# A change to a kernel

A Trainium2 kernel in raw Bass. Each change is traced through the code before it is run; then its result is given, and at the end why.

## The inputs

From the reference program:

~~~python
D_MODEL = 1024
BATCH = 1
SEQ = 1024
DEPTH = 2
N_META = 16
N_MIXERS = 2
N_ATTN_LAYERS = (DEPTH + N_MIXERS - 1) // N_MIXERS
N_REC_LAYERS = DEPTH // N_MIXERS
HEAD_DIM = 128
N_Q_HEADS = D_MODEL // HEAD_DIM
N_KV_HEADS = 2
GROUP = N_Q_HEADS // N_KV_HEADS
ATTN_IN = (N_Q_HEADS + 2 * N_KV_HEADS) * HEAD_DIM
WINDOW = 128
ATTN_BLOCK = 128
ROPE_THETA = 10000.0
REC_HEAD_DIM = 128
N_REC_HEADS = D_MODEL // REC_HEAD_DIM
REC_IN = 5 * D_MODEL
REC_CHUNK = 64
D_FF = 4 * D_MODEL
EPS = 1e-6
kernel_name = "hybrid_swa_hgrn2_meta_encoder"
_drawn_inputs = setup_inputs
def setup_inputs(seed: int = 0) -> dict:
    key = jax.random.key(seed)
    ks = jax.random.split(key, 16)
    nrm = lambda k, shape, scale: jax.random.normal(k, shape, jnp.float32) * scale
    return {
        "x": nrm(ks[0], (BATCH, SEQ, D_MODEL), 1.0),
        "meta_tokens": nrm(ks[1], (N_META, D_MODEL), 1.0),
        "mix_norm_w": 1.0 + nrm(ks[2], (DEPTH, D_MODEL), 0.02),
        "mlp_norm_w": 1.0 + nrm(ks[3], (DEPTH, D_MODEL), 0.02),
        "attn_w_in": nrm(ks[4], (N_ATTN_LAYERS, D_MODEL, ATTN_IN), D_MODEL ** -0.5),
        "attn_w_out": nrm(ks[5], (N_ATTN_LAYERS, N_Q_HEADS * HEAD_DIM, D_MODEL), (N_Q_HEADS * HEAD_DIM) ** -0.5),
        "attn_q_norm_w": 1.0 + nrm(ks[6], (N_ATTN_LAYERS, HEAD_DIM), 0.02),
        "attn_k_norm_w": 1.0 + nrm(ks[7], (N_ATTN_LAYERS, HEAD_DIM), 0.02),
        "attn_sink": nrm(ks[8], (N_ATTN_LAYERS, N_Q_HEADS), 0.5),
        "rec_w_in": nrm(ks[9], (N_REC_LAYERS, D_MODEL, REC_IN), D_MODEL ** -0.5),
        "rec_w_out": nrm(ks[10], (N_REC_LAYERS, D_MODEL, D_MODEL), D_MODEL ** -0.5),
        "rec_lb_fwd": nrm(ks[11], (DEPTH, D_MODEL), 0.5),
        "rec_lb_bwd": nrm(ks[12], (DEPTH, D_MODEL), 0.5),
        "rec_out_norm_w": 1.0 + nrm(ks[13], (N_REC_LAYERS, REC_HEAD_DIM), 0.02),
        "mlp_w_up": nrm(ks[14], (DEPTH, D_MODEL, D_FF), D_MODEL ** -0.5),
        "mlp_w_down": nrm(ks[15], (DEPTH, D_FF, D_MODEL), D_FF ** -0.5),
    }
def setup_inputs(seed=0):
    import zlib
    import numpy as np
    out = dict(_drawn_inputs(seed))
    spreads = {}
    factors = {'mix_norm_w': 4.807,
     'attn_q_norm_w': 8.0,
     'attn_k_norm_w': 8.0,
     'attn_sink': 8.0,
     'rec_lb_fwd': 5.987,
     'rec_lb_bwd': 5.963,
     'rec_out_norm_w': 20.901,
     'mlp_norm_w': 7.107}
    for name, (base, spread) in spreads.items():
        noise = np.random.default_rng([zlib.crc32(name.encode()), seed]).standard_normal(out[name].shape)
        drawn = base * np.exp(spread * noise) if base else spread * noise
        out[name] = __import__('jax').numpy.asarray(drawn.astype(out[name].dtype))
    for name, factor in factors.items():
        out[name] = (out[name] * factor).astype(out[name].dtype)
    return out
~~~

## The kernel

This version passes the check below. Parts that the changes do not touch are left out, as marked.

~~~python
from contextlib import ExitStack
import numpy as np
import concourse.bass as bass
from concourse import mybir
F32 = mybir.dt.float32
F32R = mybir.dt.float32r
U8 = mybir.dt.uint8
ALU = mybir.AluOpType
ACT = mybir.ActivationFunctionType
AX = mybir.AxisListType
P = 128
D = 1024
SEQ = 1024
META = 16
L = SEQ + META
KT = D // P
HEADS = 8
KV = 2
GROUP = HEADS // KV
FF = 4 * D
FF_GROUPS = FF // D
BLOCKS = SEQ // P
EPS = 1e-6
MASKED = -1e30
# ... lines 25 to 30 stand in the diff
QKV_TILES = HEADS + 2 * KV
OUT_TILES = KT
T_QKV = 0
T_ATT_OUT = T_QKV + QKV_TILES
T_MLP0 = T_ATT_OUT + OUT_TILES
MLP_TILES = FF_GROUPS * 2 * KT
T_REC = T_MLP0 + MLP_TILES
REC_TILES = HEADS * 5
T_REC_OUT = T_REC + REC_TILES
LATE_HEADS = 2
EARLY_HEADS = HEADS - LATE_HEADS
T_LATE = T_REC_OUT + OUT_TILES
T_MLP1 = T_LATE + LATE_HEADS
T_END = T_MLP1 + MLP_TILES
C_QKV = 0
C_ATT_OUT = C_QKV + 3 * QKV_TILES
# ... lines 47 to 49 left out
C_REC_OUT = C_REC + HEADS * HEAD_CHUNKS
# ... lines 51 to 54 left out
assert EARLY_LEFT == 2
REC_V, REC_Q, REC_G, REC_FF, REC_FB = range(5)
REC_PARTS = [(1, ALL_CHUNKS), (0, REAL_CHUNKS), (4, REAL_CHUNKS), (2, ALL_CHUNKS), (3, REAL_CHUNKS)]
def shape_constants():
    inv_freq = (np.float32(10000.0) ** (-np.arange(0, P, 2, dtype=np.float32) / np.float32(P))).astype(np.float32)
    ang = np.arange(L, dtype=np.float32)[None, :] * inv_freq[:, None]
    cos, sin = np.cos(ang).astype(np.float32), np.sin(ang).astype(np.float32)
    rope = np.stack([np.concatenate([cos, cos]), np.concatenate([-sin, sin])], axis=1)
    q, c = np.arange(P)[:, None], np.arange(P)[None, :]
    zero = np.zeros((P, P), np.float32)
    prev = np.where(c >= q, 0.0, MASKED)
    following = np.where(c <= q, 0.0, MASKED)
    interior = np.concatenate([zero[:, :META], prev, zero, following], axis=1)
    first = np.concatenate([zero[:, :META], zero, following], axis=1)
    k = np.arange(META + P)[None, :]
    of_meta = np.where((k < META) | (k - q <= P), 0.0, MASKED)
# ... lines 71 to 78 stand in the diff
def build_trunk(nc, x, meta_tokens, mix_norm_w, mlp_norm_w, attn_w_in, attn_w_out, attn_q_norm_w,
                attn_k_norm_w, attn_sink, rec_w_in, rec_w_out, rec_lb_fwd, rec_lb_bwd, rec_out_norm_w,
                mlp_w_up, mlp_w_down, rope, band, level, ident_dram, out):
    ctx = ExitStack()
    with ctx:
        ctx.enter_context(nc.allow_non_contiguous_dma("per-partition parameter columns"))
        plan = {"at": (nc.sbuf_base + 31) // 32 * 32}
        def region(nbytes):
            at = plan["at"]
            plan["at"] = at + (nbytes + 31) // 32 * 32
            assert plan["at"] <= nc.sbuf_usable_end, plan["at"]
            return at
        def at(name, shape, dt, offset):
            return nc.alloc_sbuf_tensor_at(name, shape, dt, offset=offset)
        W4 = 4
        ROW = L * W4
        reg_a = region(16 * ROW)
        reg_b = region(16 * ROW)
        reg_c = region(4 * ROW)
        h = at("h", [P, KT, L], F32, region(KT * ROW))
        w_raw = at("w_raw", [P, 2, KT, P], F32, region(2 * KT * P * W4))
        w_hi = at("w_hi", [P, 2, KT, P], F32R, region(2 * KT * P * W4))
        w_lo = at("w_lo", [P, 2, KT, P], F32R, region(2 * KT * P * W4))
# ... lines 102 to 108 stand in the diff
                n *= s
            return at(name, shape, dt, region(n * 4))
        norm_w = small("norm_w", [P, 4, KT])
        qk_gain = small("qk_gain", [P, 2, 2])
        sink = small("sink", [P, HEADS])
        neg_sink = small("neg_sink", [P, HEADS])
        eps = small("eps", [P, 1])
        q_inv = small("q_inv", [P, BLOCKS + 1, HEADS])
        out_gain = small("out_gain", [P, 1])
        lb_tab = small("lb_tab", [P, 2, 2, HEADS])
        lb_max = small("lb_max", [P, 2, HEADS])
        lb = small("lb", [P, 2, HEADS])
        lb_rest = small("lb_rest", [P, 2, HEADS])
        row_max = small("row_max", [P, GROUP])
        neg_max = small("neg_max", [P, 2, GROUP])
        den = small("den", [P, 2, GROUP])
        sink_exp = small("sink_exp", [P, 2, GROUP])
        rden = small("rden", [P, GROUP])
        block_decay = small("block_decay", [P, 2, BLOCKS])
        a_hi = at("a_hi", [P, KT, L], F32R, reg_a)
        a_lo = at("a_lo", [P, KT, L], F32R, reg_a + 8 * ROW)
        b_hi = at("b_hi", [P, KT, L], F32R, reg_b)
        b_lo = at("b_lo", [P, KT, L], F32R, reg_b + 8 * ROW)
        x_tm = at("x_tm", [P, BLOCKS, D], F32, reg_b)
        meta_tm = at("meta_tm", [META, D], F32, reg_b + 8 * D * W4)
        qT = at("qT", [P, HEADS, L], F32, reg_b)
        kT = at("kT", [P, KV, L], F32, reg_b + 8 * ROW)
        vT = at("vT", [P, KV, L], F32, reg_b + 10 * ROW)
        p_keys = at("p_keys", [P, 4, GROUP, P], F32, reg_b + 10 * ROW)
        raw = at("raw", [P, 2, L], F32, reg_b + 12 * ROW)
        swapped = at("swapped", [P, 2, L], F32, reg_b + 14 * ROW)
        v_tok = at("v_tok", [P, BLOCKS, KV * P], F32, reg_b + 12 * ROW)
        v_meta = at("v_meta", [META, KV * P], F32, reg_b + 14 * ROW)
        probs1 = at("probs1", [P, GROUP, 400], F32, reg_b + 14 * ROW + KV * P * W4)
        inv_rms = at("inv_rms", [P, L], F32, reg_c)
# ... lines 144 to 150 stand in the diff
        q_block = at("q_block", [P, GROUP, P], F32, reg_c + ROW + 2416 * W4)
        o_tok = at("o_tok", [P, GROUP, P], F32, scratch_at)
        hidden = at("hidden", [P, 2, 512], F32, reg_c + 2 * ROW)
        o_rec = at("o_rec", [P, HEADS, SEQ], F32, reg_a)
        rec_space = {"a": [reg_a + HEADS * SEQ * W4, reg_a + 16 * ROW], "c": [reg_c + ROW, reg_c + 4 * ROW]}
        def rec(where, name, shape, dt=F32):
            n = 4
            for s in shape[1:]:
                n *= s
            start, end = rec_space[where]
# ... lines 161 to 167 stand in the diff
        r_vtok = rec("a", "r_vtok", [P, BLOCKS, P])
        k_tok = rec("a", "k_tok", [P, BLOCKS, P])
        meta_key = rec("a", "meta_key", [P, META])
        meta_gate = rec("a", "meta_gate", [P, META])
        gates = rec("c", "gates", [P, L + SEQ])
        pair_w = rec("c", "pair_w", [P, BLOCKS, P])
        meta_tok = pair_w
# ... lines 175 to 180 stand in the diff
        work = ctx.enter_context(nc.psum_tensor("work", [P, 6, 512], F32))
        def sem(name):
            return ctx.enter_context(nc.semaphore(name))
        held = sem("held")
        raw_loaded = [sem("raw_loaded0"), sem("raw_loaded1")]
        w_hi_ready = sem("w_hi_ready")
        w_lo_ready = sem("w_lo_ready")
        w_used = sem("w_used")
        acc_done = sem("acc_done")
        acc_free = sem("acc_free")
        x_loaded = [sem(f"x_loaded{k}") for k in range(KT)]
        meta_loaded = sem("meta_loaded")
        ident_loaded = sem("ident_loaded")
        small_loaded = sem("small_loaded")
        first_norm_loaded = sem("first_norm_loaded")
# ... lines 196 to 239 left out
        r_act = sem("r_act")
        r_dve = sem("r_dve")
        head_done = sem("head_done")
# ... lines 243 to 249 left out
        def hold(eng, s, value):
            if isinstance(value, int) and value <= 0:
                return
            eng.wait_ge(s, value)
            if not isinstance(value, int):
                eng.sem_inc(held, 1)
        class Steps:
            def __init__(self, eng, s):
                self.eng, self.s, self.n, self.used = eng, s, 0, 0
            def __call__(self, ins):
                ins.then_inc(self.s, 1)
# ... lines 261 to 275 left out
        class QueryBlock:
            def __init__(self, unit, tiles_before, index, queries, col, key_col, keys, v_block, tiles, mask_col):
                self.unit = unit
                self.tiles_before = tiles_before
                self.index, self.queries, self.col = index, queries, col
                self.key_col, self.keys = key_col, keys
                self.v_block, self.tiles = v_block, tiles
                self.width = META + keys
                self.mask_col = mask_col
        META_QUERIES = QueryBlock(0, 2, BLOCKS, META, 0, META, P, 0, 2, 672)
        FIRST_BLOCK = QueryBlock(2, 6, 0, P, META, META, 2 * P, 0, 3, 400)
        LAST_BLOCK = QueryBlock(2 * BLOCKS, 60, BLOCKS - 1, P, META + (BLOCKS - 1) * P, META + (BLOCKS - 2) * P,
                                2 * P, BLOCKS - 2, 3, 0)
        def inner_block(n):
            return QueryBlock(n * 2 + 2, n * 8 + 4, n, P, n * P + META, n * P - (P - META), 3 * P, n - 1, 4, 0)
        def attention_steps(eng, do, step=None, per=0):
            def two(before, b, following):
                do((before, 1) if before else None, (b, 0), (b, 1), (following, 0) if following else None)
                do((b, 0), (b, 1), (following, 0) if following else None, (following, 1) if following else None)
            do(None, None, (META_QUERIES, 0), (META_QUERIES, 1))
            two(None, META_QUERIES, FIRST_BLOCK)
            two(META_QUERIES, FIRST_BLOCK, inner_block(1))
            with eng.Fori(1, BLOCKS - 2) as n:
                if step:
                    step.loop(n - 1, per)
                two(inner_block(n - 1), inner_block(n), inner_block(n + 1))
            if step:
                step.end(BLOCKS - 3, per)
            two(inner_block(BLOCKS - 3), inner_block(BLOCKS - 2), LAST_BLOCK)
            two(inner_block(BLOCKS - 2), LAST_BLOCK, None)
            do((LAST_BLOCK, 1), None, None, None)
# ... lines 307 to 319 stand in the diff
        def on_pe(eng, head, event):
            hold(eng, r_pe, head * PE_EVENTS + event + 1)
        def on_act(eng, head, event):
            hold(eng, r_act, head * ACT_EVENTS + event + 1)
        def on_dve(eng, head, event):
# ... lines 325 to 330 stand in the diff
            with eng.Fori(0, HEADS // 2 - 1) as i:
                if step:
                    step.loop(i, per)
                for j in range(2):
                    slots(i * 2 + j, i * 2 + (j + 1), i * 2 + (j + 2), j)
            if step:
                step.end(HEADS // 2 - 1, per)
            slots(HEADS - 2, HEADS - 1, None, 0)
        def pe_recurrence(pe, product, weights, first_product):
            mm, tr = nc.tensor.matmul, nc.tensor.transpose
            def blocks_of(bank, b, width=P):
                return work[:, bank + b // 4, b % 4 * P:b % 4 * P + width]
            def piece(head, k):
                if k == 0:
                    tr(work[0:META, 2, 0:P], meta_key[:], ident[:])
                    tr(work[0:META, 2, P:2 * P], r_v[:, 0:META], ident[:])
                    for b in range(BLOCKS):
                        m = tr(blocks_of(0, b), r_v[:, META + b * P:META + (b + 1) * P], ident[:])
                    m.then_inc(r_pe, 1)
                if k == 1:
                    on_act(pe, head, V_COPIED)
                    on_dve(pe, head, STARTED)
                    mm(work[:, 3, 0:P], meta_tok[0:META, 0], meta_tok[0:META, 1], start=True, stop=True)
                    for b in range(BLOCKS):
                        qs = r_q[:, b * P:(b + 1) * P]
                        mm(blocks_of(4, b), keys[:, 0, b * P:(b + 1) * P], qs, start=True, stop=False)
                        m = mm(blocks_of(4, b), keys[:, 1, b * P:(b + 1) * P], qs, start=False, stop=True)
# ... lines 358 to 368 stand in the diff
                                   half(queries[:, side], side, 1 << lv)[:, b], start=True, stop=True)
                    m.then_inc(r_pe, 1)
                if k == 8:
                    on_dve(pe, head, WIDENED + LEVELS - 1)
                    for b in range(BLOCKS - 1):
                        m = tr(blocks_of(2, b), keys[:, 0, b * P:(b + 1) * P], ident[:])
                    m.then_inc(r_pe, 1)
                if k == 9:
                    on_act(pe, head, KF_COPIED)
                    for b in range(BLOCKS - 1):
                        m = mm(blocks_of(4, b), k_tok[:, b], r_vtok[:, b], start=True, stop=True)
                    m.then_inc(r_pe, 1)
                    on_dve(pe, head, LEVELS_DONE)
                    for b in range(1, BLOCKS):
                        m = tr(blocks_of(0, b), keys[:, 1, b * P:(b + 1) * P], ident[:])
                    m.then_inc(r_pe, 1)
                if k == 10:
                    on_act(pe, head, KB_COPIED)
                    for b in range(1, BLOCKS):
                        m = mm(blocks_of(2, b), k_tok[:, b], r_vtok[:, b], start=True, stop=True)
                    m.then_inc(r_pe, 1)
                if k == 11:
                    on_dve(pe, head, SB_SCANNED)
                    for b in range(BLOCKS):
                        mm(blocks_of(4, b), r_vtok[:, b], pair_w[:, b], start=True, stop=False)
                        m = mm(blocks_of(4, b), states[:, 0, b], queries[:, 1, b * P:(b + 1) * P], start=False,
                               stop=b == BLOCKS - 1)
                        if b < BLOCKS - 1:
                            m = mm(blocks_of(4, b), states[:, 1, b], queries[:, 0, b * P:(b + 1) * P], start=False,
                                   stop=True)
                    m.then_inc(r_pe, 1)
            def sum_squares(head):
                on_act(pe, head, OUT_SQUARED)
                on_dve(pe, head, GATED)
                for j in range(2):
                    m = mm(work[:, 4 + j], ones[:], o_square[:, 4 * j:4 * j + 4].rearrange("p b t -> p (b t)"),
# ... lines 405 to 412 left out
            def slots(finished, head, proj, parity):
                early = 0
                for k in range(HEAD_CHUNKS):
                    if proj is not None:
# ... lines 417 to 420 left out
                        if head is None and k == 0:
# ... lines 422 to 429 left out
                    if k == 0 and finished is not None:
                        sum_squares(finished)
                    if head is not None:
                        piece(head, k)
                if proj is None:
# ... lines 435 to 438 left out
        def dve_recurrence(dve, step, product_done, add_to_h, rms_inverse):
            tt, ts, stt = nc.vector.tensor_tensor, nc.vector.tensor_scalar, nc.vector.scalar_tensor_tensor
            def widen(g_f, g_b, k_f, k_b, q_f, q_b, m, event):
                def sides(v):
                    return v.rearrange("p (n two m) -> p n two m", two=2, m=m)
                n = g_f.shape[1] // (2 * m)
                wide = [P, n, m]
                gf, gb = sides(g_f), sides(g_b)
                for v, side, g in ((k_f, 0, gf), (k_b, 1, gb), (q_f, 1, gf), (q_b, 0, gb)):
                    if v is not None:
                        s = sides(v)[:, :, side, :]
                        ins = tt(s, s, g[:, :, 1 - side, 0:1].to_broadcast(wide), ALU.mult)
                if event:
                    ins.then_inc(r_dve, 1)
                    on_dve(dve, *event)
                else:
                    step(ins)
                if k_b is not None:
                    tt(gb[:, :, 0, 0:1], gb[:, :, 0, 0:1], gb[:, :, 1, 0:1], ALU.mult)
                step(tt(gf[:, :, 0, 0:1], gf[:, :, 0, 0:1], gf[:, :, 1, 0:1], ALU.mult))
            def ops(head, k):
                if k == 0:
                    ts(keys[:, 0], gate_f, -1.0, 1.0, ALU.mult, ALU.add)
                    ts(keys[:, 1], gate_b, -1.0, 1.0, ALU.mult, ALU.add)
                    tt(queries[:, 1], r_q[:], gate_f, ALU.mult)
                    step(tt(queries[:, 0], r_q[:], gate_b, ALU.mult))
                    dve.sem_inc(r_dve, 1)
                    on_pe(dve, head, V_TURNED)
                if k == 1:
                    on_pe(dve, head, DIAG_DONE)
                    on_act(dve, head, META_STATE)
                    nc.vector.tensor_copy(pair_w[:, 0:4].rearrange("p b t -> p (b t)"), work[:, 4])
                    step(nc.vector.tensor_copy(pair_w[:, 4:8].rearrange("p b t -> p (b t)"), work[:, 5]))
                    dve.sem_inc(r_dve, 1)
                if 1 <= k <= LEVELS:
                    lv = k - 1
                    on_pe(dve, head, PAIR_DONE + lv)
                    widen(gate_f, gate_b, keys[:, 0], keys[:, 1], queries[:, 1], queries[:, 0], 1 << lv,
# ... lines 477 to 487 stand in the diff
                    nc.vector.tensor_copy(block_decay[:, 0], gate_f.rearrange("p (b t) -> p b t", t=P)[:, :, 0])
                    step(nc.vector.tensor_copy(block_decay[:, 1], gate_b.rearrange("p (b t) -> p b t", t=P)[:, :, 0]))
                    dve.sem_inc(r_dve, 1)
                if k == 9:
                    on_pe(dve, head, SF_DONE)
                    step(nc.vector.tensor_copy(states[:, 0, 0], meta_state[:]))
                    for b in range(BLOCKS - 1):
                        step(stt(states[:, 0, b + 1], states[:, 0, b], block_decay[:, 0, b:b + 1],
                                 work[:, 4 + b // 4, b % 4 * P:(b % 4 + 1) * P], ALU.mult, ALU.add))
                    dve.sem_inc(r_dve, 1)
                if k == 10:
                    on_pe(dve, head, SB_DONE)
                    step(nc.vector.tensor_copy(states[:, 1, BLOCKS - 2], work[:, 3, 3 * P:4 * P]))
                    for b in range(BLOCKS - 2, 0, -1):
                        step(stt(states[:, 1, b - 1], states[:, 1, b], block_decay[:, 1, b:b + 1],
                                 work[:, 2 + b // 4, b % 4 * P:(b % 4 + 1) * P], ALU.mult, ALU.add))
                    dve.sem_inc(r_dve, 1)
                if k == HEAD_CHUNKS - 1:
                    on_act(dve, head, OUT_SQUARED)
# ... lines 507 to 509 left out
            def normalize(head, quarter):
                on_act(dve, head, OUT_ROOT)
                cols = slice(quarter * 256, (quarter + 1) * 256)
                inv = k_tok[:].rearrange("p b t -> p (b t)")[:, cols]
                step(nc.vector.reciprocal(inv, inv))
                gated = o_rec[:, bass.ds(head, 1), cols].rearrange("p a t -> p (a t)")
                step(tt(gated, gated, inv, ALU.mult))
                if quarter == 3:
                    dve.sem_inc(head_done, 1)
            def meta_keys():
                ts(meta_key[:], gates[:, 0:META], -1.0, 1.0, ALU.mult, ALU.add)
                step(nc.vector.tensor_copy(meta_gate[:], gates[:, 0:META]))
                for lv in range(4):
                    widen(meta_gate[:], meta_gate[:], meta_key[:], None, None, None, 1 << lv, None)
# ... lines 524 to 538 left out
                    i = part - REC_FF
                    step(ts(dst, dst, lb_rest[:, i, bass.ds(head, 1)], lb[:, i, bass.ds(head, 1)], ALU.mult, ALU.add))
            def slots(finished, head, proj, parity):
                early = 0
                for k in range(HEAD_CHUNKS):
                    if proj is None:
                        for _ in range(EARLY_CHUNKS[k]):
                            early_out(early)
                            early += 1
                    if proj is not None and k == HEAD_CHUNKS - 1:
                        leave(proj, k)
                    if head is not None:
                        ops(head, k)
                    if head is None and k < len(ALL_CHUNKS):
                        rms_inverse(2, k, *ALL_CHUNKS[k])
                    if proj is not None and k < HEAD_CHUNKS - 1:
# ... lines 555 to 562 stand in the diff
                                split_head(n)
                if proj is None:
                    for quarter in range(4):
                        if quarter < EARLY_LEFT:
                            early_out(early + quarter)
                        normalize(head, quarter)
                    split_head(HEADS - 1)
            def early_out(c):
                n, q = c // 2, c % 2
                add_to_h(n, C_REC_OUT + c, q, *REAL_CHUNKS[q], q == 1)
            def split_head(n):
                dve.wait_ge(o_hi_split, n + 1)
                tt(b_lo[:, n, META:], o_rec[:, n], b_hi[:, n, META:].bitcast(F32), ALU.subtract).then_inc(o_split, 1)
            step(tt(lb_max[:], lb_tab[:, :, 0], lb_tab[:, :, 1], ALU.max))
            for row in range(2):
                step(tt(lb_tab[:, :, row], lb_tab[:, :, row], lb_max[:], ALU.subtract))
            dve.sem_inc(lb_ready, 1)
            dve.wait_ge(lb_exp, 1)
            step(tt(lb_max[:], lb_tab[:, :, 0], lb_tab[:, :, 1], ALU.add))
            step(nc.vector.reciprocal(lb_max[:], lb_max[:]))
            step(tt(lb[:], lb_tab[:, :, 1], lb_max[:], ALU.mult))
            step(ts(lb_rest[:], lb[:], -1.0, 1.0, ALU.mult, ALU.add))
            head_loop(dve, slots, step, REC_STEPS)
        def act_recurrence(act):
            fn = nc.scalar.activation
            def ops(head, k):
                if k == 0:
                    on_pe(act, head, V_TURNED)
                    fn(meta_tok[0:META, 0:2].rearrange("p b t -> p (b t)"), work[0:META, 2, 0:2 * P], ACT.Copy)
                    fn(r_vtok[:].rearrange("p b t -> p (b t)"), work[:, 0:2].rearrange("p b t -> p (b t)"),
                       ACT.Copy).then_inc(r_act, 1)
# ... lines 594 to 599 stand in the diff
                    fn(k_tok[:, 4:7].rearrange("p b t -> p (b t)"), work[:, 3, 0:3 * P], ACT.Copy).then_inc(r_act, 1)
                if k == 9:
                    on_pe(act, head, KB_TURNED)
                    fn(k_tok[:, 1:4].rearrange("p b t -> p (b t)"), work[:, 0, P:], ACT.Copy)
                    fn(k_tok[:, 4:8].rearrange("p b t -> p (b t)"), work[:, 1], ACT.Copy).then_inc(r_act, 1)
                if k == 11:
                    on_pe(act, head, OUT_DONE)
                    fn(o_square[:].rearrange("p b t -> p (b t)"), work[:, 4:6].rearrange("p b t -> p (b t)"),
                       ACT.Square).then_inc(r_act, 1)
            def root(head):
                on_pe(act, head, SQ_SUMMED)
                fn(o_square[:].rearrange("p b t -> p (b t)"), work[:, 4:6].rearrange("p b t -> p (b t)"),
                   ACT.Sqrt, bias=eps[:], scale=1.0 / P).then_inc(r_act, 1)
            def leave(head, k):
                part, q, off, wd, last = PART_CHUNKS[k]
                if part == REC_V:
                    return
                hold(act, acc_free, C_REC + head * HEAD_CHUNKS + k + 3)
                if part in (REC_Q, REC_G):
                    src = r_q[:, off - META:off - META + wd] if part == REC_Q else \
                        o_rec[:, bass.ds(head, 1), off - META:off - META + wd].rearrange("p a t -> p (a t)")
                    fn(sig[:, 0:wd], src, ACT.Sigmoid).then_inc(rec_sig, 1)
                else:
                    at0 = off if part == REC_FF else L - META + off
                    g = gates[:, at0:at0 + wd]
                    fn(g, g, ACT.Sigmoid).then_inc(rec_sig, 1)
            def split_head(n):
                act.wait_ge(acc_free, C_REC_OUT + 2)
                act.wait_ge(head_done, n + 1)
                fn(b_hi[:, n, META:], o_rec[:, n], ACT.Copy).then_inc(o_hi_split, 1)
            def slots(finished, head, proj, parity):
                for k in range(HEAD_CHUNKS):
                    if proj is None and k == 0:
                        split_head(0)
                        split_head(1)
                    if k == 0 and finished is not None:
                        root(finished)
                    if proj is not None and k == HEAD_CHUNKS - 1:
                        leave(proj, k)
                    if head is not None:
                        ops(head, k)
                    if proj is not None and k < HEAD_CHUNKS - 1:
                        leave(proj, k)
                    if proj is None:
                        for n in SPLIT_IN_SLOT.get(k, ()):
                            if n >= 2:
                                split_head(n)
                if proj is None:
                    root(head)
                    split_head(HEADS - 1)
            act.wait_ge(lb_ready, 1)
            fn(lb_tab[:].rearrange("p a b c -> p (a b c)"), lb_tab[:].rearrange("p a b c -> p (a b c)"),
# ... lines 652 to 654 left out
        def _(sp):
# ... lines 656 to 675 left out
            for g in range(KV):
                load(g, g, w_tile(attn_w_in[0], 0, (HEADS + g) * P))
            load_pairs(T_QKV + KV, attn_w_in[0], 0, HEADS)
            for g in range(KV):
                load(KV + HEADS + g, g, w_tile(attn_w_in[0], 0, (HEADS + KV + g) * P))
            load_pairs(T_ATT_OUT, attn_w_out[0], 0, OUT_TILES)
            load_mlp(T_MLP0, 0)
            if LAYERS > 1:
                with sp.Fori(0, HEADS // 2) as i:
                    for hh in range(2):
                        for part, (col, _) in enumerate(REC_PARTS):
# ... lines 687 to 689 left out
                for j in range(LATE_HEADS):
                    row = (EARLY_HEADS + j) * P
                    load(T_LATE + j, j, rec_w_out[0][row:row + P, :].rearrange("p (n c) -> p n c", c=P))
# ... lines 693 to 726 left out
        def _(pe):
            mm, tr = nc.tensor.matmul, nc.tensor.transpose
            def weights(t):
                hold(pe, w_lo_ready, t + 3)
            def product(c, bank, slot, hi, lo, off, n, ks=KT, inputs=None):
                hold(pe, acc_free, c + 1)
                for k in range(ks):
                    if inputs:
                        inputs(k)
                    for w, a in ((w_hi, hi), (w_hi, lo), (w_lo, hi)):
                        m = mm(acc[:, bank, 0:n], w[:, slot, k], a[:, k, off:off + n],
                               start=(k == 0 and w is w_hi and a is hi), stop=(k == ks - 1 and w is w_lo))
                m.then_inc(acc_done, 1)
            def late_product(c, bank, which, off, n):
                hold(pe, acc_free, c + 1)
                for j in range(LATE_HEADS):
                    head = EARLY_HEADS + j
                    for w, a in ((w_hi, b_hi), (w_hi, b_lo), (w_lo, b_hi)):
                        wt = w[:, j, bass.ds(which, 1)].rearrange("p a c -> p (a c)")
                        m = mm(acc[:, bank, 0:n], wt, a[:, head, off:off + n],
                               start=(j == 0 and w is w_hi and a is b_hi), stop=(j == LATE_HEADS - 1 and w is w_lo))
                m.then_inc(acc_done, 1)
            def tile(t, c, slot, hi, lo, chunks):
                weights(t)
                for n, (off, width) in enumerate(chunks):
                    product(c + n, (slot * len(chunks) + n) % 2, slot, hi, lo, off, width)
            def pairs(t0, c0, hi, lo, tiles, chunks, start=0):
# ... lines 754 to 756 left out
            def first_product(n, c, hi, lo, chunks):
                product(c, 0, 0, hi, lo, *chunks[0],
                        inputs=lambda k: pe.wait_ge(x_ready, 1 + KT * n + k + 1))
                for j, (off, width) in enumerate(chunks):
                    mm(work[:, j, 0:width], ones[:], sum_sq[:, off:off + width], start=True,
                       stop=True).then_inc(rms_summed, 1)
            def first_tile(n, t, c, hi, lo, chunks):
                weights(t)
                first_product(n, c, hi, lo, chunks)
                for q, (off, width) in enumerate(chunks[1:]):
                    product(c + 1 + q, (1 + q) % 2, 0, hi, lo, off, width)
            def mlp(n, t0, c0, x_hi, x_lo, z_hi, z_lo, chunks):
# ... lines 769 to 771 left out
                def group(g, first):
# ... lines 773 to 776 left out
                    pairs(t, c, x_hi, x_lo, KT, chunks, start=1 if first else 0)
# ... lines 778 to 781 left out
                    for q, (off, width) in enumerate(chunks):
# ... lines 783 to 786 left out
                    pairs(t, c, z_hi, z_lo, KT, chunks, start=1)
# ... lines 788 to 793 left out
            for k in range(KT):
# ... lines 795 to 800 left out
                for b in range(BLOCKS):
# ... lines 802 to 805 left out
            def q_squares(n):
                hold(pe, q_sq_ready, n + KV + 1)
                hold(pe, q_sq_taken, n)
                for b in range(BLOCKS):
                    mm(work[:, 3, b:b + 1], square[:, META + b * P:META + (b + 1) * P], ones[:, 0:1],
                       start=True, stop=True)
                mm(work[0:META, 3, BLOCKS:BLOCKS + 1], square[:, 0:META], ones[:, 0:1],
                   start=True, stop=True).then_inc(q_sq_summed, 1)
            def k_squares(g):
# ... lines 815 to 817 left out
                for j, (off, width) in enumerate(ALL_CHUNKS):
                    m = mm(work[:, j, 0:width], ones[:], square[:, off:off + width], start=True, stop=True)
# ... lines 820 to 828 left out
            with pe.Fori(2, HEADS // 2 + 1) as i:
# ... lines 830 to 837 left out
            pe.wait_ge(q_sq_taken, HEADS)
            pe.wait_ge(k_root, KV)
            for g in range(KV):
                for b in range(BLOCKS):
# ... lines 842 to 847 left out
            def scores(b, g):
                nq = b.queries
                hold(pe, q_staged, b.unit + g + 1)
                hold(pe, masked, b.unit + g)
                for hd in range(GROUP):
                    lhs = q_block[:, hd, 0:nq]
                    mm(work[0:nq, hd, 0:META], lhs, kT[:, g, 0:META], start=True, stop=True)
                    m = mm(work[0:nq, hd, META:b.width], lhs, kT[:, g, bass.ds(b.key_col, b.keys)],
                           start=True, stop=True)
                m.then_inc(scores_done, 1)
            def turn_output(b, g):
                nq = b.queries
# ... lines 860 to 864 left out
            def outputs(b, g):
                probs, nq = (probs0, probs1)[g], b.queries
# ... lines 867 to 878 left out
                for hd in range(GROUP):
                    for j in range(b.tiles):
# ... lines 881 to 883 left out
                        m = mm(acc[0:nq, 0, hd * P:(hd + 1) * P], p_keys[0:n, j, hd, 0:nq], v,
# ... lines 885 to 896 left out
            pairs(T_ATT_OUT, C_ATT_OUT, a_hi, a_lo, OUT_TILES, ALL_CHUNKS)
            mlp(1, T_MLP0, C_MLP0, b_hi, b_lo, a_hi, a_lo, ALL_CHUNKS)
            if LAYERS > 1:
# ... lines 900 to 902 left out
                pe.wait_ge(o_split, HEADS - POOL_HEADS)
                for n in range(OUT_TILES):
                    for q, (off, wd) in enumerate(REAL_CHUNKS):
# ... lines 906 to 909 left out
            for n in range(KT):
# ... lines 911 to 913 left out
                for b in range(BLOCKS):
# ... lines 915 to 918 left out
        def _(dve):
# ... lines 920 to 944 left out
            def project_out(c0, n0, w, lo, hi, chunks, split, own_tiles=True):
# ... lines 946 to 949 left out
                def residual(i, j):
                    for q, (o, wd) in enumerate(chunks):
# ... lines 952 to 954 left out
                    if split is not None:
# ... lines 956 to 970 left out
            def mlp(norm, c0, n0, w, z_hi, z_lo, x_lo, x_hi, chunks, split):
# ... lines 972 to 974 left out
                def up(g, which, j, n0, norm):
                    for q, (off, wd) in enumerate(chunks):
                        n = n0 + q
                        s = (j * m + q) % 2
                        if norm is not None:
# ... lines 980 to 1015 left out
            def head_out(c, s, norm=False, between=None):
                for q, (off, wd) in enumerate(ALL_CHUNKS):
# ... lines 1018 to 1037 left out
            def take_q_sum(n):
                hold(dve, q_sq_summed, n + KV + 1)
                nc.vector.tensor_copy(q_inv[:, 0:BLOCKS, bass.ds(n, 1)],
                                      work[:, 3, 0:BLOCKS].rearrange("p (b a) -> p b a", a=1))
                step(nc.vector.tensor_copy(q_inv[0:META, BLOCKS, bass.ds(n, 1)], work[0:META, 3, BLOCKS:BLOCKS + 1]))
# ... lines 1043 to 1050 left out
            step(nc.vector.tensor_copy(level_mask[:], level_f32[:]))
# ... lines 1052 to 1058 left out
            rounds = HEADS // 2 - 1
# ... lines 1060 to 1063 left out
            with dve.Fori(2, HEADS // 2 + 1) as i:
# ... lines 1065 to 1070 left out
            for g in range(KV):
                rotate_last = rotate(KV + HEADS - 1, 1, qh(HEADS - 1), 0)
                for q, (off, wd) in enumerate(ALL_CHUNKS):
# ... lines 1074 to 1078 left out
                if g == 0:
                    take_q_sum(HEADS - 1)
# ... lines 1081 to 1086 left out
            def soft_max(b, g):
                probs, nq, w = (probs0, probs1)[g], b.queries, b.width
                hold(dve, scores_done, b.unit + g + 1)
                hold(dve, pv_done, b.unit + (g - 1))
                for hd in range(GROUP):
                    ins = nc.vector.tensor_tensor_reduce(
                        probs[0:nq, hd, 0:w], work[0:nq, hd, 0:w], band_mask[0:nq, b.mask_col:b.mask_col + w],
                        1.0, LOWEST, ALU.add, ALU.max, row_max[0:nq, hd:hd + 1])
                step(ins)
# ... lines 1096 to 1102 left out
            def split_output(b, g):
                nq = b.queries
# ... lines 1105 to 1110 left out
            def scale_output(b, g):
                nq = b.queries
# ... lines 1113 to 1117 left out
                step(tt(o_tok[0:nq], acc[0:nq, 0, :].rearrange("p (h d) -> p h d", h=GROUP),
                        rden[0:nq].unsqueeze(2).to_broadcast([nq, GROUP, P]), ALU.mult))
# ... lines 1120 to 1142 left out
        def _(act):
            fn = nc.scalar.activation
# ... lines 1145 to 1151 left out
            for i, g in enumerate((attn_q_norm_w, attn_k_norm_w)):
# ... lines 1153 to 1157 left out
            for i, t in enumerate((rec_lb_fwd, rec_lb_bwd)):
                for r in range(2):
                    act.dma_start(lb_tab[:, i, r], col(t[r])).then_inc(small_loaded, 16)
            act.dma_start(level_f32[:], level).then_inc(small_loaded, 16)
            def split_input(n, w, which, hi, off, width):
                ds = bass.ds(which, 1)
                fn(hi[:, ds, off:off + width], h[:, ds, off:off + width], ACT.Identity,
                   scale=norm_w[:, w, ds]).then_inc(x_hi_ready, 1)
                hold(act, x_ready, n + 1)
                fn(square[:, off:off + width].rearrange("p (a n) -> p a n", a=1), h[:, ds, off:off + width],
                   ACT.Square).then_inc(square_ready, 1)
            def rms_roots(n, chunks):
                for j, (off, width) in enumerate(chunks):
                    act.wait_ge(rms_summed, n + j + 1)
                    fn(inv_rms[:, off:off + width], work[:, j, 0:width], ACT.Sqrt, bias=eps[:],
# ... lines 1173 to 1178 left out
            def mlp(c0, z_hi, chunks):
# ... lines 1180 to 1182 left out
                with act.Fori(0, FF_GROUPS) as g:
                    with act.Fori(0, KT // 2) as i:
                        for j in range(2):
                            for q, (off, wd) in enumerate(chunks):
# ... lines 1187 to 1189 left out
                                fn(hidden[:, s, 0:wd], hidden[:, s, 0:wd], ACT.Square).then_inc(hid_sq, 1)
                                hold(act, hid_sq, n + 1)
                                fn(z_hi[:, bass.ds(i * 2 + j, 1), off:off + wd].rearrange("p a n -> p (a n)"),
                                   hidden[:, s, 0:wd], ACT.Copy).then_inc(hid_hi_ready, 1)
            act.wait_ge(ones_ready, 2)
            act.wait_ge(first_norm_loaded, 16)
            for k in range(KT):
                act.wait_ge(turned, k + 1)
                b0 = 3 * (k % 2)
                fn(h[:, k, 0:META], work[:, b0 + 2, 0:META], ACT.Copy)
                fn(h[:, k, META + 512:], work[:, b0 + 1, :], ACT.Copy).then_inc(h_ready, 1)
# ... lines 1201 to 1207 left out
            def head(n, s):
# ... lines 1209 to 1212 left out
                fn(square[:], raw[:, s], ACT.Square).then_inc(q_sq_ready, 1)
            def k_norm_root(n):
                act.wait_ge(q_sq_summed, n + 1)
                for j, (off, wd) in enumerate(ALL_CHUNKS):
                    r = fn(vT[:, n, off:off + wd], work[:, j, 0:wd], ACT.Sqrt, bias=eps[:], scale=1.0 / P)
# ... lines 1218 to 1224 left out
            with act.Fori(2, HEADS // 2 + 1) as i:
# ... lines 1226 to 1228 left out
            fn(q_inv[:], q_inv[:], ACT.Sqrt, bias=eps[:], scale=1.0 / P).then_inc(q_inv_ready, 1)
# ... lines 1230 to 1232 left out
            for g in range(KV):
                for b in range(0, BLOCKS, 4):
                    fn(v_tok[:, b:b + 4, g * P:(g + 1) * P],
                       work[:, 2 * g + b // 4, :].rearrange("p (b d) -> p b d", b=4), ACT.Copy).then_inc(v_copied, 1)
            fn(v_meta[:], work[0:META, 4, 0:KV * P], ACT.Copy).then_inc(v_copied, 1)
            act.wait_ge(q_inv_ready, 3)
            def stage_q(b, g):
                hold(act, scores_done, b.unit + g)
                fn(q_block[:, :, 0:b.queries], qT[:, g * GROUP:(g + 1) * GROUP, bass.ds(b.col, b.queries)],
                   ACT.Copy).then_inc(q_staged, 1)
            def exps(b, g):
                probs, nq, w = (probs0, probs1)[g], b.queries, b.width
                hold(act, max_ready, b.unit + g + 1)
                for hd in range(GROUP):
                    head = g * GROUP + hd
                    fn(probs[0:nq, hd, 0:w], probs[0:nq, hd, 0:w], ACT.Exp, bias=neg_max[0:nq, g, hd:hd + 1],
                       scale=q_inv[0:nq, bass.ds(b.index, 1), head:head + 1].rearrange("p a h -> p (a h)"),
                       accum_out=den[0:nq, g, hd:hd + 1])
                fn(sink_exp[0:nq, g], sink_exp[0:nq, g], ACT.Exp).then_inc(exp_done, 1)
            def copy_p(b, g):
                e, nq = b.tiles_before + g * b.tiles, b.queries
                for j in range(b.tiles):
                    hold(act, p_turned, e + (j - 1))
                    n = META if j == 0 else P
                    fn(p_keys[0:n, j, :, 0:nq],
                       work[0:n, 4 + tile_bank(e, j), :].rearrange("p (h q) -> p h q", h=GROUP)[:, :, 0:nq],
                       ACT.Copy).then_inc(p_copied, 1)
            def split_o(b, g):
                hold(act, o_turned, b.unit + g + 1)
                fn(a_hi[:, g * GROUP:(g + 1) * GROUP, bass.ds(b.col, b.queries)],
                   acc[:, 1, :].rearrange("p (h d) -> p h d", h=GROUP)[:, :, 0:b.queries],
                   ACT.Copy).then_inc(o_hi_ready, 1)
# ... lines 1265 to 1278 left out
            if LAYERS > 1:
# ... lines 1280 to 1282 left out
                project_out(3 * KT, 3, a_hi, META, SEQ)
                rms_roots(9, REAL_CHUNKS)
                mlp(C_MLP1, b_hi, REAL_CHUNKS)
            for n in range(KT):
# ... lines 1287 to 1289 left out
                fn(out_tm[:, n % 2, 4:8].rearrange("p b f -> p (b f)"), work[:, 2 * (n % 2) + 1],
                   ACT.Copy).then_inc(out_copied[1], 1)
SMALL_LOADS = 3 + 6 + 1 + 1 + 4 + 1
def kernel(**inputs):
# ... lines 1294 to 1299 left out
    arrays = {f"in_{n}": np.ascontiguousarray(inputs[n]) for n in names}
# ... lines 1301 to 1303 left out
    args.append(nc.dram_tensor("out_0", (1, SEQ, D), F32, kind="ExternalOutput").ap())
# ... lines 1305 to 1307 left out
~~~

## The check

Each version is built for the chip and then run in the instruction-level simulator with its race detector on. The run must end, and the outputs must be finite and agree with the reference within bounds. A version can fail by a data race, a semaphore race, a deadlock, NaN or inf, wrong values, a read of memory that it has not written, or a refusal by the build. The simulator fills memory that was never written with NaN and refuses most reads of bytes that still belong to an earlier tile.

## Change 1, to the kernel above

~~~diff
--- before.py
+++ after.py
@@ -25,6 +25,7 @@
 LOWEST = -3e38
 LEVELS = 7
 LAYERS = 2
+MERGE_FROM = 2
 REC_STEPS = 2 * 59
 ALL_CHUNKS = [(0, 352), (352, 344), (696, 344)]
 REAL_CHUNKS = [(META, 512), (META + 512, 512)]
@@ -71,8 +72,7 @@
     band = np.concatenate([interior, first, of_meta], axis=1).astype(np.float32)
     s, t = np.arange(P)[:, None], np.arange(P)[None, :]
     pairs = [(s // (2 << l) == t // (2 << l)) & (s >> l != t >> l) for l in range(LEVELS)]
-    level = np.stack([v.reshape(P, -1, 2, 1 << l).transpose(0, 2, 1, 3).reshape(P, 2, P // 2)
-                      for l, v in enumerate(pairs)], axis=1)
+    level = np.stack(pairs, axis=1)
     ident = np.eye(P, dtype=np.float32)
     return {"rope": np.ascontiguousarray(rope, dtype=np.float32), "band": band,
             "level": np.ascontiguousarray(level.astype(np.float32)), "ident": ident}
@@ -102,7 +102,7 @@
         ones = at("ones", [P, P], F32, region(P * W4))
         ident = at("ident", [P, P], F32, region(P * W4))
         scratch_at = region(512 * W4)
-        level_mask = at("level_mask", [P, LEVELS, 2, P // 2], U8, region(LEVELS * P))
+        level_mask = at("level_mask", [P, LEVELS, P], U8, region(LEVELS * P))
         def small(name, shape, dt=F32):
             n = 1
             for s in shape[1:]:
@@ -144,7 +144,7 @@
         sum_sq = at("sum_sq", [P, L], F32, reg_c + ROW)
         square = at("square", [P, L], F32, reg_c + 3 * ROW)
         rope_tab = at("rope_tab", [P, 2, L], F32, reg_c + ROW)
-        level_f32 = at("level_f32", [P, LEVELS, 2, P // 2], F32, reg_c + 2 * ROW)
+        level_f32 = at("level_f32", [P, LEVELS, P], F32, reg_c + 2 * ROW)
         cos, sin = rope_tab[:, 0], rope_tab[:, 1]
         probs0 = at("probs0", [P, GROUP, 400], F32, reg_c + ROW)
         band_mask = at("band_mask", [P, 816], F32, reg_c + ROW + 1600 * W4)
@@ -161,7 +161,9 @@
             rec_space[where][0] = start + (n + 31) // 32 * 32
             assert rec_space[where][0] <= end, name
             return at(name, shape, dt, start)
+        keys_at = rec_space["a"][0]
         keys = rec("a", "keys", [P, 2, SEQ])
+        queries_at = rec_space["a"][0]
         queries = rec("a", "queries", [P, 2, SEQ])
         r_v = rec("a", "r_v", [P, L])
         r_q = rec("a", "r_q", [P, SEQ])
@@ -175,6 +177,9 @@
         meta_state = rec("a", "meta_state", [P, P])
         states = at("states", [P, 2, BLOCKS, P], F32, reg_a + HEADS * SEQ * W4)
         o_square = k_tok
+        merged_keys = k_tok
+        keys_row = at("keys_row", [P, 3 * SEQ + 2 * P], F32, keys_at)
+        queries_row = at("queries_row", [P, 3 * SEQ + 2 * P], F32, queries_at)
         sig = at("sig", [P, 512], F32, scratch_at)
         out_tm = at("out_tm", [P, 2, BLOCKS, P], F32, reg_a)
         acc = ctx.enter_context(nc.psum_tensor("acc", [P, 2, 512], F32))
@@ -307,13 +312,15 @@
         V_TURNED, DIAG_DONE, PAIR_DONE = 0, 1, 2
         KF_TURNED, SF_DONE, KB_TURNED, SB_DONE, OUT_DONE, SQ_SUMMED = 9, 10, 11, 12, 13, 14
         PE_EVENTS = 15
-        V_COPIED, META_STATE, KF_COPIED, KB_COPIED, OUT_SQUARED, OUT_ROOT = range(6)
-        ACT_EVENTS = 6
+        V_COPIED, META_STATE, MERGED = range(3)
+        KF_COPIED, KB_COPIED, OUT_SQUARED, OUT_ROOT = range(MERGED + LEVELS - MERGE_FROM, MERGED + LEVELS - MERGE_FROM + 4)
+        ACT_EVENTS = OUT_ROOT + 1
         STARTED, DIAG_COPIED, WIDENED = 0, 1, 2
         LEVELS_DONE, SF_SCANNED, SB_SCANNED, GATED = 9, 10, 11, 12
         DVE_EVENTS = 13
         PART_CHUNKS = [(part, q, off, wd, q == len(chunks) - 1)
                        for part, (_, chunks) in enumerate(REC_PARTS) for q, (off, wd) in enumerate(chunks)]
+        NORMALIZE_IN_SLOT = {0: (0,), 1: (1,), 2: (2, 3)}
         SPLIT_IN_SLOT = {0: (0, 1, 2, 3, 4, 5), 4: (6,)}
         POOL_HEADS = 6
         gate_f, gate_b = gates[:, META:META + SEQ], gates[:, L:L + SEQ]
@@ -325,6 +332,9 @@
             hold(eng, r_dve, head * DVE_EVENTS + event + 1)
         def half(row, side, m):
             return row.rearrange("p (b n two m) -> p b n two m", two=2, m=m, n=P // (2 * m))[:, :, :, side, :]
+        def both_sides(row, start, n, m):
+            v = row[:, start:start + 2 * (SEQ + m)].rearrange("p (s x) -> p s x", s=2)[:, :, 0:n]
+            return v.rearrange("p s (n two m) -> p n s two m", two=2, m=m)[:, :, :, 0, :]
         def head_loop(eng, slots, step=None, per=0):
             slots(None, None, 0, 0)
             slots(None, 0, 1, 1)
@@ -358,11 +368,17 @@
                     m.then_inc(r_pe, 1)
                 if 1 <= k <= LEVELS:
                     lv = k - 1
-                    if lv > 0:
+                    if lv >= MERGE_FROM:
+                        on_act(pe, head, MERGED + lv - MERGE_FROM)
+                    elif lv > 0:
                         on_dve(pe, head, WIDENED + lv - 1)
                     if lv == 1:
                         on_act(pe, head, META_STATE)
-                    for side, key_row in ((0, 1), (1, 0)):
+                    if lv >= MERGE_FROM:
+                        for b in range(BLOCKS):
+                            m = mm(blocks_of(2 * (lv % 2), b), merged_keys[:, b],
+                                   both_sides(queries_row, b * P, P, 1 << lv), start=True, stop=True)
+                    for side, key_row in ((0, 1), (1, 0)) if lv < MERGE_FROM else ():
                         for b in range(BLOCKS):
                             m = mm(work[:, 2 * (lv % 2) + side, b * (P // 2):(b + 1) * (P // 2)],
                                    keys[:, key_row, b * P:(b + 1) * P],
@@ -477,11 +493,15 @@
                           (head, WIDENED + lv))
                     mw = 1 << lv
                     nodes = P // (2 * mw)
-                    for side in range(2):
+                    if lv >= MERGE_FROM:
+                        ins = nc.vector.copy_predicated(
+                            pair_w[:], level_mask[:, lv].unsqueeze(1).to_broadcast([P, BLOCKS, P]),
+                            work[:, 2 * (lv % 2):2 * (lv % 2) + 2].rearrange("p b (c t) -> p (b c) t", t=P))
+                    for side in range(2) if lv < MERGE_FROM else ():
                         ins = nc.vector.copy_predicated(
                             half(pair_w[:].rearrange("p b t -> p (b t)"), side, mw),
-                            level_mask[:, lv, side].rearrange("p (n m) -> p n m", m=mw).unsqueeze(1)
-                            .to_broadcast([P, BLOCKS, nodes, mw]),
+                            level_mask[:, lv].rearrange("p (n two m) -> p n two m", two=2, m=mw)[:, :, side]
+                            .unsqueeze(1).to_broadcast([P, BLOCKS, nodes, mw]),
                             work[:, 2 * (lv % 2) + side].rearrange("p (b n m) -> p b n m", n=nodes, m=mw))
                     step(ins)
                 if k == LEVELS:
@@ -555,8 +575,9 @@
                         leave(proj, k)
                     if proj is not None and k == 9:
                         meta_keys()
-                    if finished is not None and k < 4:
-                        normalize(finished, k)
+                    if finished is not None:
+                        for quarter in NORMALIZE_IN_SLOT.get(k, ()):
+                            normalize(finished, quarter)
                     if proj is None:
                         for n in SPLIT_IN_SLOT.get(k, ()):
                             if n >= POOL_HEADS:
@@ -594,6 +615,13 @@
                 if k == 1:
                     on_pe(act, head, DIAG_DONE)
                     fn(meta_state[:], work[:, 3, 0:P], ACT.Copy).then_inc(r_act, 1)
+                lv = k - 1
+                if MERGE_FROM <= lv < LEVELS:
+                    if lv == MERGE_FROM:
+                        hold(act, head_done, head)
+                    on_dve(act, head, WIDENED + lv - 1)
+                    fn(merged_keys[:].rearrange("p b t -> p (b t)").rearrange("p (n s m) -> p n s m", s=2, m=1 << lv),
+                       both_sides(keys_row, 0, SEQ, 1 << lv), ACT.Copy).then_inc(r_act, 1)
                 if k == 8:
                     on_pe(act, head, KF_TURNED)
                     fn(k_tok[:, 0:4].rearrange("p b t -> p (b t)"), work[:, 2], ACT.Copy)
~~~

### Trace

1. The diff, hunk by hunk.
- `MERGE_FROM = 2`: new constant.
- `level` becomes `[P, LEVELS, P]`; `level_mask` and `level_f32` are reshaped, same byte counts.
- `keys_at`, `queries_at` record offsets. `merged_keys = k_tok`. `keys_row` and `queries_row` are new tensors `[P, 3328]` placed at those offsets.
- ACT events are renumbered: MERGED 2..6, KF_COPIED 7, KB_COPIED 8, OUT_SQUARED 9, OUT_ROOT 10, `ACT_EVENTS` 11 (`r_act`).
- `NORMALIZE_IN_SLOT` and the helper `both_sides` are added.
- PE, lv ≥ 2: waits MERGED, then one matmul per block into `work` banks 0-1 or 2-3.
- DVE, lv ≥ 2: one `copy_predicated` into `pair_w`; lv < 2 gets a new mask view.
- DVE `normalize` quarters move to slots 0, 1, 2, 2.
- - ACT, k = 3..7: waits on `r_dve` (at k = 3 first on `head_done`), copies `keys_row` into `merged_keys`, increments `r_act`.

2. `r_act` count per head. V_COPIED 1, META_STATE 1, k = 3..7 give 5, k = 8, 9, 11 give 3, `root` gives 1. The total is 11, equal to `ACT_EVENTS`. `root(finished)` runs at k = 0 before the next head's V_COPIED, so the order matches the indices. `r_pe` still gets one increment per level and `r_dve` is unchanged. DVE `step` calls per slot: one `step(ins)` per level and two per quarter over four quarters, so `REC_STEPS` stands.

3. `both_sides` shapes and bounds. Take lv = 2, m = 4, on `keys_row`: the slice is 0..2056, split into two parts of 1028, each cut to 1024. With `two=0` selected, s = 0 reads elements 8n..8n+3, which is `keys[:, 0]` side 0. s = 1 reads 1028+8n.., which is `keys[:, 1]` at 8n+4, side 1.
At lv = 6 (m = 64) the highest element is 1088+896+63 = 2047, the last element of `keys`.
For `queries_row`, b = 7, m = 64: the slice ends at 896+2176 = 3072 ≤ 3328. The highest element read is 896+1088+63 = 2047, inside `queries`. The pattern has partition plus three free dims, 128 elements, equal to the output width.

4. Values. The old side 0 used `keys[:, 1]` against `queries[:, 0]` side-0 columns; the mask keeps only s in side 1. The old side 1 used `keys[:, 0]` against `queries[:, 1]`, with s in side 0. The merged stationary has side 0 from `keys[:, 0]` and side 1 from `keys[:, 1]`. The merged moving operand has side 0 from `queries[:, 0]` and side 1 from `queries[:, 1]`, in natural column order. `pairs` keeps only opposite sides of one node, so the kept products are the same. For lv < 2, `level_mask[:, lv]` viewed `(n two m)` at `side` gives the same elements as the old transpose. The arithmetic agrees.

5. Who writes the bytes under the new names? Nothing writes `keys_row` or `queries_row`. The last writers before the new reads are `ts(keys[:, 0], gate_f, ...)`, `tt(queries[:, 1], r_q[:], gate_f, ...)`, their counterparts for `keys[:, 1]` and `queries[:, 0]`, and `widen`, all through `keys` and `queries`. The ACT copy at head 0, k = 3 is the first access to `keys_row`: `fn(merged_keys..., both_sides(keys_row, 0, SEQ, 1 << lv), ACT.Copy)`.
Is an alias read the same as existing aliasing? Each printed alias is written under its own name before it is read: `states` over `keys` is written by `tensor_copy(states[:, 0, 0], ...)` and `stt`, and `v_tok` over `raw` is written by ACT. `o_square` and `meta_tok` are the same Python object as their base. `keys_row` is a separate `alloc_sbuf_tensor_at` tensor whose bytes were last written as `keys`. The check refuses most reads of bytes that still belong to another tile, and this read, an ordinary ScalarE copy, falls under it on every schedule, at head 0, lv = 2. The PE read of `queries_row` follows directly and has the same fault.

6. Deadlock on the new waits? ACT at k = 3 holds `head_done ≥ head`. `head_done` rises at quarter 3 of `normalize(finished)`, now in DVE slot 2. That needs OUT_ROOT, issued by ACT at k = 0, plus PAIR_DONE+1 from PE level 1, which needs only WIDENED+0 and META_STATE. DVE `leave(proj, k)` in slots 0-2 handles `REC_V` and returns before any wait on ACT. Head 0 has value 0, so `hold` returns. Head 1 needs 1, given by `normalize(0, 3)`. ACT then waits WIDENED+1 from DVE k = 2. No cycle forms in the printed lines.

7. `k_tok` reuse. `normalize` reads and writes it as `inv`; the `head_done` hold orders the first merge after that, since each `step` precedes `dve.sem_inc(head_done, 1)`. The body of `Steps` is left out.
PE's read at level lv against the ACT merge at lv+1: ACT waits WIDENED+lv, which DVE raises after `on_pe(PAIR_DONE + lv)`.
PE level 6 read against ACT's k = 8 write: `on_pe(act, head, KF_TURNED)` follows level 6, and matmuls complete in program order.
ACT merge at lv = 6 against ACT's k = 8 write: linked through MERGED+4, PE and KF_TURNED.

8. `keys` and `queries` against `widen`. ACT reads after WIDENED+lv−1. The next `widen` waits PAIR_DONE+lv, which PE raises after waiting MERGED. PE reads `queries` after MERGED, which carries WIDENED+lv−1 through ACT. Both directions are ordered.

9. PSUM banks. Level 2 writes banks 0-1, last read by the `copy_predicated` of level 0, stepped at DVE k = 1, before WIDENED+1. Level 3 writes banks 2-3, last read by level 1's copies at k = 2, before WIDENED+2. ACT's read of bank 3 (META_STATE) precedes level 1. Four `start=True, stop=True` matmuls share a bank; the Trainium skill, PSUM — Partial Sum Buffer, states that `first_mm` clears bits and not data, so earlier columns survive. The DVE read has a single PSUM input and a U8 mask in SBUF, and the view `p (b c) t` is contiguous over two banks, giving `[P, 8, 128]`.

10. Weighing. Counts, bounds, values, waits and banks close; the tightest ordering, the merge into `k_tok`, is closed by `hold(act, head_done, head)`. What stays open is step 5: two new tensors are read without ever being written under their names, over bytes written as `keys` and `queries`. That occurs on every schedule at head 0, k = 3. The run is expected to stop there with a refused read; the remaining chance of a pass lies in the simulator tracking raw fixed-offset tensors by address alone.

Verdict before the run: it reads memory that it has not written, or goes out of bounds (chance of passing: 35 in 100).

### Result

The version read memory that it had not written, or went out of bounds.

~~~text
RuntimeError: Attempt to read data for sbuf tensor keys_row_111 (id: 68) accessed memory that's potentially conflicting with
  - keys_99 (line 92, 
~~~

## Trying a fix

Step 5 found this: `keys_row_111` in the message is the new `keys_row`, and `keys_99` is `keys`, whose name the bytes were written under; the message is cut after "line 92". `queries_row` over `queries` has the same slip. A repair must make each row and its written views one tensor.

~~~diff
--- before.py
+++ after.py
@@ -162,9 +162,9 @@
             assert rec_space[where][0] <= end, name
             return at(name, shape, dt, start)
-        keys_at = rec_space["a"][0]
-        keys = rec("a", "keys", [P, 2, SEQ])
-        queries_at = rec_space["a"][0]
-        queries = rec("a", "queries", [P, 2, SEQ])
-        r_v = rec("a", "r_v", [P, L])
+        keys_row = rec("a", "keys_row", [P, 4 * SEQ + L])
+        queries_row = keys_row[:, 2 * SEQ:4 * SEQ + L]
+        keys = keys_row[:, 0:2 * SEQ].rearrange("p (s t) -> p s t", s=2)
+        queries = keys_row[:, 2 * SEQ:4 * SEQ].rearrange("p (s t) -> p s t", s=2)
+        r_v = keys_row[:, 4 * SEQ:4 * SEQ + L]
         r_q = rec("a", "r_q", [P, SEQ])
         r_vtok = rec("a", "r_vtok", [P, BLOCKS, P])
@@ -179,6 +179,4 @@
         o_square = k_tok
         merged_keys = k_tok
-        keys_row = at("keys_row", [P, 3 * SEQ + 2 * P], F32, keys_at)
-        queries_row = at("queries_row", [P, 3 * SEQ + 2 * P], F32, queries_at)
         sig = at("sig", [P, 512], F32, scratch_at)
         out_tm = at("out_tm", [P, 2, BLOCKS, P], F32, reg_a)
~~~

Writers and merged readers now share one tensor, at unchanged addresses: 5136 elements replace 2048, 2048 and 1040. The longest slice in `queries_row` ends at 3072 of 3088. New risks are a left-out line that needs `keys`, `queries` or `r_v` as a tensor rather than a view, and `states`, which still overlays only the first 2048 elements, if ownership went by whole tensors. A pass is likely. Chance of passing: 83 in 100.

The patched version passed the check.

The run confirms that `keys_row` and `queries_row` cut from the written tensor satisfy the check; it was not run on a chip. The patch only quiets the check: addresses, instructions and waits are unchanged, and nothing is given up. "A repair must make each row and its written views one tensor" is too strong: by the code, two ScalarE copies from `half(keys[:, side], side, 1 << lv)` would need no `keys_row`, though `queries_row` would still need its own repair. No other place shows the slip.

## Why change 1 failed

The rule comes from the check, not from a skill page: the simulator refuses most reads of bytes that still belong to another tensor, this one among them. Before the change, `keys` and `queries` were written and read under their own names, which protected these lines. `r_dve` and, for PE, `r_act` already order the new reads after `widen`. By the code the addresses are right and the read waits for its writer, so only the checker objects.

The trace in hindsight. Step 5 decided it, and it holds. The message settles step 10's doubt: the simulator follows fixed-offset tensors by identity, not by address alone. The read of `queries_row` was never reached in the failing run; in the patched version it is a slice of the written tensor. Step 7 leaned on the left-out body of `Steps`, and step 6 on the left-out DVE `leave`; the patched version keeps those waits and `NORMALIZE_IN_SLOT`, which supports both in the simulator only.

To carry over. When a change adds a fixed-offset tensor over existing bytes to obtain a wider view, check that, before each read under the new name, the last write of those bytes went through that same tensor; an earlier write under it does not help if another tensor has written the bytes since. A view cut from the tensor that is actually written, as `queries_row` from `keys_row` in the patched version, is accepted by the simulator.
